# A change to a kernel

A Trainium2 kernel in raw Bass. Each change is traced through the code before it is run; then its result is given, and at the end why.

## The inputs

From the reference program:

~~~python
D_MODEL = 1024
BATCH = 1
SEQ = 512
DEPTH = 1
DEC_BATCH = 8
DEC_SEQ = 1
PAST_LEN = 4096
PAGE_SIZE = 128
CHUNK = 128
A_HEADS = 8
A_HEAD_DIM = D_MODEL // A_HEADS
A_WIDTH = A_HEADS * A_HEAD_DIM
B_HEAD_DIM = 64
B_HEADS = D_MODEL // B_HEAD_DIM
B_WIDTH = B_HEADS * B_HEAD_DIM
W_LORA = 64
A_LORA = 64
G_LORA = 128
SHIFT_WIDTH = 3 * B_WIDTH + W_LORA + A_LORA + G_LORA
OFF_U = 0
OFF_V = A_WIDTH
OFF_SHIFT = 2 * A_WIDTH
OFF_GATE_A = OFF_SHIFT + SHIFT_WIDTH
OFF_GATE_B = OFF_GATE_A + D_MODEL
IN_COLS = OFF_GATE_B + D_MODEL
N_GROUPS = 4
EXPERTS_PER_GROUP = 8
N_EXPERTS = N_GROUPS * EXPERTS_PER_GROUP
TOP_K = 2
D_EXPERT = 256
RMS_EPS = 1e-6
LN_EPS = 1e-5
GN_EPS = 64e-5
kernel_name = 'hybrid_sgu_rwkv7_hmoe_step'
~~~

The reference program's inputs, by name, type and shape:

~~~text
x_prompt: float32 [1, 512, 1024]
x_sample: float32 [8, 1, 1024]
state_wkv: float32 [1, 8, 16, 64, 64]
state_shift: float32 [1, 8, 3328]
norm_mix_w: float32 [1, 1024]
w_in: float32 [1, 1024, 7424]
sgu_ln_w: float32 [1, 8, 128]
sgu_ln_b: float32 [1, 8, 128]
sgu_w_s: float32 [1, 8, 128, 128]
sgu_b: float32 [1, 8, 128]
rwkv_mu: float32 [1, 3328]
w_lora_up: float32 [1, 64, 1024]
w_bias: float32 [1, 1024]
a_lora_up: float32 [1, 64, 1024]
a_bias: float32 [1, 1024]
g_lora_up: float32 [1, 128, 1024]
k_k: float32 [1, 1024]
k_a: float32 [1, 1024]
r_k: float32 [1, 16, 64]
lnx_w: float32 [1, 16, 64]
lnx_b: float32 [1, 16, 64]
proj_a: float32 [1, 1024, 1024]
proj_b: float32 [1, 1024, 1024]
w_out: float32 [1, 1024, 1024]
norm_ffn_w: float32 [1, 1024]
router_group: float32 [1, 1024, 4]
router_group_bias: float32 [1, 4]
router_expert: float32 [1, 1024, 32]
router_expert_bias: float32 [1, 32]
moe_w_gate: float32 [1, 32, 1024, 256]
moe_w_up: float32 [1, 32, 1024, 256]
moe_w_down: float32 [1, 32, 256, 1024]
norm_final_w: float32 [1024]
~~~

## The kernel

This version passes the check below. Parts that the changes do not touch are left out, as marked.

~~~python
import math
from contextlib import ExitStack
import concourse.bass as bass
from concourse import mybir
F32 = mybir.dt.float32
I32 = mybir.dt.int32
ALU = mybir.AluOpType
ACT = mybir.ActivationFunctionType
AX = mybir.AxisListType
P = 128
D = 1024
NK = D // P
TP = 512
TS = 8
T = TP + TS
TH = T // 2
NT = TP // P
HD = 64
NP = D // P
CH = 64
NC = TP // CH
G = 2
GP = NP // G
LEVELS = (2, 4, 8, 16, 32)
OFF_V = D
OFF_SHIFT = 2 * D
SHIFT = 3 * D + 256
NSH = SHIFT // P
OFF_GA = OFF_SHIFT + SHIFT
OFF_GB = OFF_GA + D
NE = 32
NG = 4
EG = NE // NG
DE = 256
CAP = P // 2
SLOTS = 7
SPARE = 26 % SLOTS
EXTRA = 2 * T // CAP
DECAY = -math.exp(-0.5)
RMS_EPS, LN_EPS, GN_EPS = 1e-6, 1e-5, 64e-5
VEC_NAMES = ("norm_mix_w", "w_bias", "a_bias", "k_k", "k_a", "r_k", "lnx_w", "lnx_b", "norm_ffn_w", "rwkv_mu")
VEC = {name: (n * NP, NSH if name == "rwkv_mu" else NP) for n, name in enumerate(VEC_NAMES)}
NVEC = (len(VEC_NAMES) - 1) * NP + NSH
class Steps:
    def __init__(self, eng, sem, base=0):
        self.eng, self.sem, self.n, self.base = eng, sem, 0, base
    def did(self, ins):
        ins.then_inc(self.sem, 1)
        self.n += 1
    def wait(self):
        self.eng.wait_ge(self.sem, self.base + self.n)
RSQRT_STEPS = 1 + 3 * 3
RKV_STEPS = 2 * (3 * 3 + 2 + 3 + 2)
GATING_STEPS = 2 * ((NT + 1) + (NT + 1) + RSQRT_STEPS + NT + 3 + 2)
def rsqrt(eng, step, y, x, t):
    bits = y.bitcast(I32)
    step.did(eng.tensor_scalar(bits, x.bitcast(I32), -0.5, float(0x5f3759df), ALU.mult, ALU.add))
    step.wait()
    for _ in range(3):
        step.did(eng.tensor_tensor(t, y, y, ALU.mult))
        step.wait()
        step.did(eng.scalar_tensor_tensor(out=t, in0=t, scalar=-0.5, in1=x, op0=ALU.mult, op1=ALU.mult))
        step.wait()
        step.did(eng.scalar_tensor_tensor(out=y, in0=t, scalar=1.5, in1=y, op0=ALU.add, op1=ALU.mult))
        step.wait()
def halves(ap):
    return ap[:, :, 0:TH]
def split(ap):
    return ap.rearrange("p (a t) -> p a t", a=2)
def vec(m, name):
    start, rows = VEC[name]
    return m.vecs[:, start:start + rows]
def open_phase(nc):
    ctx, sems = ExitStack(), []
    def sem(name):
        sems.append(nc.alloc_semaphore(name))
        return sems[-1]
    def close():
        nc.clear_and_free_semaphores(sems)
        nc.all_engine_barrier()
    ctx.callback(close)
    return ctx, (lambda n, s, d=F32: ctx.enter_context(nc.sbuf_tensor(n, s, d))), \
        (lambda n, s, d=F32: ctx.enter_context(nc.psum_tensor(n, s, d))), sem
def constants(eng, m, step, s_ident, wide, wide1t):
    def select(view, op, base, pattern, cm, fill):
        step.wait()
        step.did(eng.affine_select(out=view, in_=view, compare_op=op, fill=fill, base=base,
                                   pattern=pattern, channel_multiplier=cm))
    step.did(eng.memset(m.ident[:, :], 0.0))
    step.did(eng.memset(wide[:, :, :], 0.0))
    step.did(eng.memset(wide1t[:, :], 0.0))
# ... lines 92 to 94 left out
    step.did(eng.memset(m.causal[:, :], 1.0))
    select(m.ident[:, :], ALU.not_equal, 0, [[-1, P]], 1, 1.0)
    step.wait()
    eng.sem_inc(s_ident, 1)
# ... lines 99 to 117 left out
    for half in range(2):
        own = slice(HD * half, HD * (half + 1))
        step.did(eng.tensor_copy(m.levels[own, :, :], wide[own, :, own]))
        step.did(eng.tensor_copy(m.level1t[own, :], wide1t[own, own]))
        step.did(eng.tensor_copy(m.ident2[own, :], m.ident[own, own]))
    step.wait()
def phase_tokens(nc, m, a):
    ctx, sb, ps, sem = open_phase(nc)
    with ctx:
# ... lines 127 to 145 left out
        def _(eng):
            constants(eng, m, Steps(eng, s_const), s_ident, wide, wide1t)
        @block.sync
        def _(eng):
            for j in range(NT):
                eng.dma_start(x[:, j, :], a["x_prompt"][0, j * P:(j + 1) * P, :]).then_inc(s_x[j], 16)
            eng.dma_start(x[0:TS, NT, :], a["x_sample"][:, 0, :]).then_inc(s_x[NT], 16)
        @block.scalar
        def _(eng):
            for name, (start, n) in VEC.items():
                ap = m.flat[name]
                eng.dma_start(rows[start:start + n, :], ap.rearrange("(r c) -> r c", c=P)).then_inc(s_vec, 16)
            eng.dma_start(shift_rows[:, :], a["state_shift"][0]).then_inc(s_shift, 16)
            eng.wait_ge(s_zero, 1)
            for j in range(NT + 1):
                n = P if j < NT else TS
                eng.wait_ge(s_x[j], 16)
                if j:
                    eng.wait_ge(s_sq, j)
                eng.activation(sq[0:n, :], x[0:n, j, :], ACT.Square, accum_out=ms[0:n, j:j + 1]).then_inc(s_sq, 1)
# ... lines 166 to 188 left out
        def _(eng):
            eng.wait_ge(s_ident, 1)
            eng.wait_ge(s_vec, 16 * len(VEC))
            eng.transpose(psv[:, 0:NVEC], rows[0:NVEC, :], m.ident[0:NVEC, 0:NVEC]).then_inc(s_vt, 1)
            eng.wait_ge(s_shift, 16)
            for c in range(NSH):
                last = eng.transpose(pss[:, c * TS:(c + 1) * TS], shift_rows[:, c * P:(c + 1) * P], m.ident[0:TS, 0:TS])
            last.then_inc(s_st, 1)
            for j in range(NT + 1):
                n = P if j < NT else TS
                eng.wait_ge(s_scaled, j + 1)
                for h in range(2):
                    if j >= 2:
                        eng.wait_ge(s_xe, 2 * (j - 2) + h + 1)
                    for k in range(4):
                        kk = 4 * h + k
                        last = eng.transpose(psx[:, 2 * (j % 2) + h, k * n:(k + 1) * n], x[0:n, j, kk * P:(kk + 1) * P],
                                             m.ident[0:n, 0:n])
                    last.then_inc(s_xt, 1)
def shift_mix(eng, step, m, cols, diff, out, mu, prev):
    step.did(eng.tensor_tensor(diff[:, 0:TP], cols[:, 0:TP], cols[:, 1:TP + 1], ALU.subtract))
    step.did(eng.tensor_tensor(diff[:, TP:T], prev, cols[:, TP + 1:T + 1], ALU.subtract))
    step.wait()
    step.did(eng.scalar_tensor_tensor(out=out, in0=diff[:, :], scalar=mu, in1=cols[:, 1:T + 1],
                                      op0=ALU.mult, op1=ALU.add))
    step.wait()
def project(eng, out, weights, xT):
    for h in range(2):
        for k in range(NK):
            last = eng.matmul(out[:, h, 0:TH], weights[:, k, :], xT[:, k, h * TH:(h + 1) * TH],
                              start=(k == 0), stop=(k == NK - 1))
    return last
def w_cols(w_in, at):
    return w_in[0, :, at].rearrange("(k p) c -> p k c", p=P)
def phase_lora_inputs(nc, m, a):
    ctx, sb, ps, sem = open_phase(nc)
    with ctx:
# ... lines 226 to 238 left out
        def _(eng):
            for n in range(2):
                at = OFF_SHIFT + 3 * D + n * P
                eng.dma_start(w[:, n], w_cols(a["w_in"], slice(at, at + P))).then_inc(s_w[n], 16)
            eng.dma_start(ws[:, :, :], a["sgu_w_s"][0].rearrange("h t s -> t h s")).then_inc(s_ws, 16)
        @block.gpsimd
        def _(eng):
            eng.wait_ge(s_ws, 16)
            eng.affine_select(out=ws[:, :, :], in_=ws[:, :, :], compare_op=ALU.is_ge, fill=0.0, base=0,
                              pattern=[[0, NP], [-1, P]], channel_multiplier=1).then_inc(s_wm, 1)
        @block.tensor
        def _(eng):
            for n in range(2):
                eng.wait_ge(s_w[n], 16)
                project(eng, psp[:, n], w[:, n], m.xT).then_inc(s_p, 1)
            eng.wait_ge(s_wm, 1)
            for h in range(NP):
                last = eng.transpose(psw[:, h // 4, (h % 4) * P:(h % 4 + 1) * P], ws[:, h, :], m.ident[:, :])
            last.then_inc(s_wt, 1)
            eng.wait_ge(s_we, 1)
            eng.matmul(ps0[:, 0:NP], m.ones[0:1, :], m.wst[0:1, :, 0], start=True, stop=True).then_inc(s_wt, 1)
        @block.scalar
        def _(eng):
            for n in range(2):
                eng.wait_ge(s_p, n + 1)
                eng.activation(split(cols[:, n, 1:T + 1]), halves(psp[:, n]), ACT.Copy).then_inc(s_e, 1)
            eng.wait_ge(s_xs, 1)
            eng.activation(m.lora_in[0:HD, :], xs[0:HD, 0, :], ACT.Tanh)
            eng.activation(m.lora_in[HD:P, :], xs[HD:P, 0, :], ACT.Copy)
            eng.wait_ge(s_xs, 2)
            eng.activation(m.gate_in[:, :], xs[:, 1, :], ACT.Tanh, scale=0.5).then_inc(s_t, 1)
# ... lines 270 to 318 left out
            def load(slot, pair):
                for j in range(3):
                    eng.dma_start(w[:, slot, j], w_cols(a["w_in"], bass.ds(pair * P + (OFF_SHIFT + j * D), P)))\
                       .then_inc(s_w[slot], 16)
                eng.dma_start(lw[0:HD, slot, :], a["w_lora_up"][0, :, bass.ds(pair * P, P)]).then_inc(s_w[slot], 16)
                eng.dma_start(lw[HD:P, slot, :], a["a_lora_up"][0, :, bass.ds(pair * P, P)]).then_inc(s_w[slot], 16)
# ... lines 325 to 334 left out
                    def proj(j):
                        n = 3 * h + j
                        eng.wait_ge(s_cols, i * 6 + (n + 1))
                        project(eng, psp[n % 2], w[:, h, j], m.xT).then_inc(s_proj, 1)
                    def z(rows, s_out, s_free, v):
                        eng.wait_ge(s_free, i * 2 + v)
                        for half in range(2):
                            last = eng.matmul(psz[:, half, 0:TH], lw[rows, h, :], m.lora_in[rows, half * TH:(half + 1) * TH],
                                              start=True, stop=True)
                        last.then_inc(s_out, 1)
# ... lines 345 to 367 left out
                    def copy_cols(j):
                        eng.wait_ge(s_proj, i * 6 + (3 * h + j + 1))
                        eng.wait_ge(used[j], i * 2 + h + 1)
                        eng.activation(split(cols[j][:, 1:T + 1]), halves(psp[(3 * h + j) % 2]), ACT.Copy).then_inc(s_cols, 1)
                    def half_tanh(out, sem_in, free, bias, sem_out):
                        eng.wait_ge(sem_in, i * 2 + h + 1)
                        eng.wait_ge(free, i * 2 + h + 1)
                        eng.activation(split(out[:, :]), halves(psz), ACT.Tanh, scale=0.5,
                                       bias=m.half_bias[:, bias, bass.ds(i * 2 + h, 1)]).then_inc(sem_out, 1)
# ... lines 377 to 405 left out
                    def at(t):
                        return t[:, bass.ds(pair, 1), :].rearrange("p a t -> p (a t)")
                    def col(name, add=0):
                        return m.vecs[:, bass.ds(pair + (VEC[name][0] + add), 1)]
                    def shifted(j, out):
                        eng.wait_ge(s_cols, i * 6 + (3 * h + j + 3))
                        prev = m.shift_prev[:, bass.ds(pair + j * NP, 1), :].rearrange("p a t -> p (a t)")
                        shift_mix(eng, body, m, cols[j], diff, out, col("rwkv_mu", j * NP), prev)
                        last = m.shift_last[:, :, bass.ds(pair + j * NP, 1)].rearrange("p t a -> p (t a)")
                        eng.tensor_copy(last, cols[j][:, TP:T + 1]).then_inc(used[j], 1)
# ... lines 416 to 450 left out
def load_uv(eng, m, a, slot, h):
    for n, off in enumerate((OFF_V, 0)):
        eng.dma_start(m.w_uv[:, slot, n], w_cols(a["w_in"], slice(h * P + off, h * P + off + P))).then_inc(m.s_uv[slot], 16)
def phase_chunks(nc, m, a):
    ctx, sb, ps, sem = open_phase(nc)
    with ctx:
        pi = sb("ck_pi", [P, NP, CH])
        L = sb("ck_L", [P, NP, 2, P])
# ... lines 459 to 465 left out
        X = sb("ck_X", [P, NP, CH])
        Z = sb("ck_Z", [P, NP, CH])
        W = sb("ck_W", [P, NP, CH])
# ... lines 469 to 474 left out
        def pair_sems(name):
            return [sem(f"k_{name}{g}") for g in range(G)]
# ... lines 477 to 481 left out
        NL = len(LEVELS)
        block = ctx.enter_context(nc.Block())
        sto = v2[0:HD].rearrange("p n a t -> p n (a t)")
        def grp(g):
            return slice(g * GP, (g + 1) * GP)
        def b4(ap):
            return ap[:, 0:GP * P].rearrange("p (n c) -> p n c", c=P)
        def b64(ap):
            return ap[:, 0:GP * HD].rearrange("p (n c) -> p n c", c=HD)
        lo, hi = slice(0, HD), slice(HD, P)
        def own_blocks(eng, out, weights, moving, g):
            for n in range(GP):
                p = g * GP + n
                for rows in (lo, hi):
                    last = eng.matmul(out[rows, n, :], weights[rows, p, :], moving[rows, p, :], start=True, stop=True)
            return last
        def running(c, first, last):
            return m.cum[:, :, :].rearrange("p n (c t) -> p n c t", t=CH + 1)[:, :, bass.ds(c, 1), first:last]\
                .rearrange("p n a t -> p n (a t)")
        def after(c):
            return (c + 1) % NC
        def a_r_rows(eng, c, rows, which):
            at = bass.ds(c * CH, CH)
            eng.tensor_tensor(L[rows, :, which, 0:CH], m.kk[rows, :, at], running(c, 0, CH)[rows], ALU.mult).then_inc(s_ar, 1)
            eng.tensor_tensor(L[rows, :, which, CH:P], m.r[rows, :, at], running(c, 1, CH + 1)[rows], ALU.mult)\
               .then_inc(s_ar, 1)
        def b_k_rows(eng, c, rows):
            at = bass.ds(c * CH, CH)
            others = hi if rows == lo else lo
            eng.tensor_tensor(bk[rows, :, rows], m.br[rows, :, at], pi[rows, :, :], ALU.mult).then_inc(s_bk, 1)
            eng.tensor_tensor(bk[rows, :, others], m.k[rows, :, at], pi[rows, :, :], ALU.mult).then_inc(s_bk, 1)
        @block.tensor
        def _(eng):
            for n in range(3):
                last = eng.transpose(bank[1][2][0:3 * NSH, n * P:(n + 1) * P],
                                     m.shift_last[:, 3 * n:3 * n + 3, :].rearrange("p t c -> p (t c)"), m.ident[:, :])
            last.then_inc(s_sh, 1)
            eng.wait_ge(s_lw, 6)
            for n in range(6):
                for rows in (lo, hi):
                    last = eng.matmul(bank[1][3][rows, n * HD:(n + 1) * HD],
                                      W[rows, n, :], m.ident[rows, rows], start=True, stop=True)
            last.then_inc(s_sv, 1)
            for c in range(NC):
# ... lines 526 to 539 left out
                for g in range(G):
# ... lines 541 to 547 left out
                    for n in range(GP):
                        p = g * GP + n
                        eng.transpose(b4(b[2])[:, n, :], bk[:, p, :], m.ident[:, :])
                    for n in range(GP):
                        p = g * GP + n
                        last = eng.transpose(b4(b[3])[:, n, :], v2[:, p].rearrange("p a t -> p (a t)"), m.ident[:, :])
                    last.then_inc(s_tb[g], 1)
                for g in range(G):
# ... lines 556 to 558 left out
                    for n in range(GP):
                        for rows in (lo, hi):
                            last = eng.matmul(b64(b[0])[rows, n, :], nb[rows, g * GP + n, :], m.ident[rows, rows],
                                              start=True, stop=True)
                    last.then_inc(s_nt[g], 1)
# ... lines 564 to 615 left out
            for g in range(G):
                eng.wait_ge(s_s0[g], NC * 2 + 2)
                eng.wait_ge(s_y_e[g], NC * 2 + 2)
                for n in range(GP):
                    last = eng.transpose(b4(bank[g][2])[0:HD, n, :], st[:, g * GP + n, :], m.ident[:, :])
                last.then_inc(s_fin, 1)
        @block.scalar
# ... lines 623 to 627 left out
            def exponentials(c, n):
                eng.activation(pi[:, :, :], running(c, 1, CH + 1), ACT.Exp, scale=-1.0).then_inc(s_pi, 1)
                for half in range(2):
                    ins = eng.activation(v2[:, :, half, :], m.v[:, :, bass.ds(c * CH, CH)], ACT.Copy)
                ins.then_inc(s_v2, 1)
                eng.wait_ge(s_pi, n + 1)
                eng.activation(running(c, 0, CH + 1), running(c, 0, CH + 1), ACT.Exp).then_inc(s_px, 1)
# ... lines 635 to 770 left out
def phase_gating(nc, m, a):
    ctx, sb, ps, sem = open_phase(nc)
    with ctx:
# ... lines 774 to 815 left out
        def _(eng):
            def v_columns(h):
                eng.wait_ge(m.s_uv[h % 2], (h // 2) * 32 + 32)
                eng.wait_ge(s_gv, h + 1)
                project(eng, psv, w[:, h % 2, 0], m.xT).then_inc(s_pv, 1)
            def turn_v(h):
                eng.wait_ge(s_gv, h + 2)
                eng.wait_ge(s_ve, h + 1)
                for c in range(NT):
                    eng.transpose(pst[:, c * P:(c + 1) * P], gv[:, c * P:(c + 1) * P], m.ident[:, :])
                eng.transpose(psx[0:TS, 0:P], gv[:, TP:T], m.ident[:, :]).then_inc(s_t, 1)
            def u_columns(h):
                eng.wait_ge(s_gu, h + 1)
                project(eng, psu, w[:, h % 2, 1], m.xT).then_inc(s_pu, 1)
            def spatial(h):
                eng.wait_ge(s_vn, h + 1)
                eng.wait_ge(s_ya, h + 1)
                for c in range(NT):
                    eng.matmul(pss[:, c * P:(c + 1) * P], vn[:, c, :], m.wst[:, h, :], start=True, stop=True)
                eng.transpose(psw[:, 0:TS], vn[0:TS, NT, :], m.ident[0:TS, 0:TS]).then_inc(s_sp, 1)
            v_columns(0)
            for h in range(NP):
# ... lines 838 to 846 left out
            def gelu_v(h):
                eng.wait_ge(s_pv, h + 1)
                eng.activation(split(gv[:, :]), halves(psv), ACT.Gelu_apprx_tanh).then_inc(s_gv, 1)
# ... lines 850 to 912 left out
def load_merge(eng, m, a, n):
    c = slice(n % NP * P, n % NP * P + P)
    gate, proj = (OFF_GA, "proj_a") if n < NP else (OFF_GB, "proj_b")
    eng.dma_start(m.w_merge[:, n % 4, 0], w_cols(a["w_in"], slice(gate + c.start, gate + c.stop))).then_inc(m.s_merge[n % 4], 16)
    eng.dma_start(m.w_merge[:, n % 4, 1], w_cols(a[proj], c)).then_inc(m.s_merge[n % 4], 16)
def phase_merge(nc, m, a):
    ctx, sb, ps, sem = open_phase(nc)
    with ctx:
# ... lines 921 to 952 left out
        def pairs(c):
            return (2 * c, 2 * c + 1) if 0 <= c < NP // 2 else ()
        def by_pair(ap):
            return ap[:, 0:NP * TS].rearrange("p (n b) -> p n b", b=TS)
        @block.sync
        def _(eng):
            eng.dma_start(gl[:, :], a["g_lora_up"][0]).then_inc(s_gl, 16)
            eng.dma_start(m.gf[:, :], a["norm_ffn_w"].partition_broadcast(P).rearrange("p l d -> p (l d)")).then_inc(m.s_rt, 16)
            for name, cols in (("group", slice(0, NG)), ("expert", slice(NG, NG + NE))):
                eng.dma_start(m.rt[:, :, cols], a["router_" + name][0].rearrange("(k p) c -> p k c", p=P)).then_inc(m.s_rt, 16)
# ... lines 963 to 976 left out
        def _(eng):
            def lora(p):
                eng.wait_ge(s_og, p)
                for half in range(2):
                    last = eng.matmul(psl[:, half, 0:TH], gl[:, p * P:(p + 1) * P], m.gate_in[:, half * TH:(half + 1) * TH],
                                      start=True, stop=True)
                last.then_inc(s_l, 1)
            for n in range(2 * NP):
# ... lines 985 to 996 left out
                if n == 5:
                    eng.wait_ge(s_ys, 1)
                    for rows in (lo, hi):
                        last = eng.matmul(psn[0][rows, 0:HD], ys[rows, :], m.ident[rows, rows], start=True, stop=True)
                    last.then_inc(s_yst, 1)
                if n == 6:
# ... lines 1003 to 1052 left out
            def do(ins):
                step.did(ins)
                step.wait()
# ... lines 1056 to 1074 left out
            def normed(p):
                y = m.r[:, p, 0:TP]
                do(eng.scalar_tensor_tensor(out=y, in0=y, scalar=math.sqrt(HD), in1=var[:, p // 2 % 2, p % 2],
                                            op0=ALU.mult, op1=ALU.mult))
                do(eng.scalar_tensor_tensor(out=y, in0=y, scalar=vec(m, "lnx_w")[:, p:p + 1], in1=m.bonus[:, p, 0:TP],
                                            op0=ALU.mult, op1=ALU.add))
                eng.scalar_tensor_tensor(out=y, in0=y, scalar=vec(m, "lnx_b")[:, p:p + 1], in1=og[:, p, 0:TP],
                                         op0=ALU.add, op1=ALU.mult).then_inc(s_yb, 1)
# ... lines 1083 to 1128 left out
        def _(eng):
            eng.wait_ge(s_ybs, 1)
            step = Steps(eng, s_pool)
            def do(ins):
                step.did(ins)
                step.wait()
            step.did(eng.tensor_tensor(m.S[:, :, :], m.S[:, :, :], over_i(wd), ALU.mult))
            do(eng.tensor_tensor(T1, over_j(sa[:, :]), over_i(b), ALU.mult))
            do(eng.tensor_tensor(m.S[:, :, :], m.S[:, :, :], T1, ALU.add))
            do(eng.tensor_tensor(T1, over_j(v), over_i(k), ALU.mult))
            eng.tensor_tensor(m.S[:, :, :], m.S[:, :, :], T1, ALU.add).then_inc(s_sdone, 1)
def load_gate_up(eng, m, a, x, expert):
    for n, src in enumerate((a["moe_w_gate"], a["moe_w_up"])):
        eng.dma_start(m.wgu[x][:, n], src[0, bass.ds(expert, 1)].rearrange("a (p k) f -> p (a k) f", p=P))\
           .then_inc(m.s_gate_up[x], 16)
def load_down(eng, m, a, x, expert):
    eng.dma_start(m.wd[x][:, :, :], a["moe_w_down"][0, bass.ds(expert, 1)].rearrange("a (k p) c -> p (a k) c", p=P))\
       .then_inc(m.s_down[x], 16)
EMPTY = 1 << 14
PITCH = 1 << 10
def phase_tail(nc, m, a):
    ctx, sb, ps, sem = open_phase(nc)
    NTT = NT + 1
    NL = NG + NE
    with ctx:
        w_hi = sb("tl_w", [P, NK // 2 * D])
        x2w = sb("tl_x2", [P, NT, D])
        x2s = sb("tl_x2s", [P, D])
        xnT_all = sb("tl_xnT", [P, 2 * NK * P])
# ... lines 1158 to 1194 left out
        psA = ps("tl_psA", [P, 2, 512])
        psB = ps("tl_psB", [P, 2, 512])
        psT = ps("tl_psT", [P, 2, 512])
        psC = ps("tl_psC", [P, 2, 512])
        psr, psl = psC[:, 0, :], psC[:, 1, :]
        pso = (psA, psB)
        psg = (psA[:, 0, :], psA[:, 1, :])
        psd = (psB[:, 0, :], psB[:, 1, :])
        psh = psr
        ranks_of = psl[:, 0:(NTT + 1) * NE].rearrange("p (t e) -> p t e", e=NE)
# ... lines 1205 to 1224 left out
        m.wgu += [as_slot(m.w_lo[:, :]), as_slot(m.mg_flat[:, 0:2 * NK * DE]), as_slot(w_hi[:, :])]
        m.wd += [x2w[:, 0:2, :], x2w[:, 2:4, :], xnT_all[:, :].rearrange("p (k c) -> p k c", c=D)]
        fx = m.w_lo[:, :].rearrange("p (j d) -> p j d", d=D)
        fy = [t[:, 0:4 * D].rearrange("p (j c d) -> p j c d", j=2, c=2) for t in m.wide[0:2]]
        fys, fxs = m.wd[0], m.wd[1][0:TS, 0, :]
        diag = w_hi[:, 0:4 * P].rearrange("p (j c s) -> p j c s", j=2, c=2)
        junk = w_hi[:, D:3 * D].rearrange("p (n d) -> p n d", d=D)
        gf = m.gf
        square_out = {0: xn[:, 1, :], NT: xn[:, 1, :], 1: xn[:, 2, :], 2: xn[:, 3, :], 3: xnT_all[:, 0:D]}
        s_x = [sem(f"o_in{j}") for j in range(NTT)]
# ... lines 1235 to 1258 left out
        def x2(j):
            return x2w[:, j, :] if j < NT else x2s[0:TS, :]
        def passes(eng):
            eng.wait_ge(s_passes, 1)
            return eng.value_load(m.passes[0:1, 0:1], min_val=1, max_val=EXTRA)
        @code.sync
        def _(eng):
            eng.dma_start(w_parts[1], a["w_out"][0, NK // 2 * P:D].rearrange("(k p) c -> p k c", p=P)).then_inc(s_w, 16)
            for j in range(NT):
                eng.dma_start(x2w[:, j, :], a["x_prompt"][0, j * P:(j + 1) * P, :]).then_inc(s_x[j], 16)
            eng.dma_start(x2s[0:TS, :], a["x_sample"][:, 0, :]).then_inc(s_x[NT], 16)
            for x in range(4):
# ... lines 1271 to 1305 left out
            eng.dma_start(fxs, m.d_x2[TP:T, :]).then_inc(s_fx, 16)
            eng.dma_start(gf[:, :], a["norm_final_w"].partition_broadcast(P)).then_inc(s_fx, 16)
            eng.wait_ge(s_y[0], n * 16 + NE // 2 * 16)
            eng.wait_ge(s_y[1], NE // 2 * 16)
# ... lines 1310 to 1319 left out
            eng.wait_ge(s_out, 16 * NTT)
        @code.gpsimd
        def _(eng):
            eng.iota(pr[:, :], [[-1, NE]], base=NE, channel_multiplier=0, allow_small_or_imprecise_dtypes=True).then_inc(s_io, 1)
            eng.iota(nth[:, :], [[1, EXTRA]], base=0, channel_multiplier=0, allow_small_or_imprecise_dtypes=True).then_inc(s_io, 1)
            eng.iota(slots, [[1, CAP]], base=0, channel_multiplier=0, allow_small_or_imprecise_dtypes=True).then_inc(s_io, 1)
            for j, i in at.items():
                eng.iota(val[:, :, i], [[PITCH, 2]], base=j * P - EMPTY, channel_multiplier=1,
                         allow_small_or_imprecise_dtypes=True).then_inc(s_io, 1)
            eng.memset(xidx[:, :], EMPTY).then_inc(s_io, 1)
            for t in (oh, rk, top, logits, member, pg):
                eng.memset(t[tuple([slice(None)] * len(t.shape))], 0.0).then_inc(s_io, 1)
            def gather(p):
                eng.indirect_dma_start(out=xg[:, p % 2, :], out_offset=None, in_=m.d_tok,
                                       in_offset=bass.IndirectOffsetOnAxis(ap=gidx[:, p:p + 1], axis=0),
                                       bounds_check=T - 1, oob_is_err=False).then_inc(s_in[p % 2], 16)
            def scatter(x, rows):
                eng.indirect_dma_start(out=m.d_y2, out_offset=bass.IndirectOffsetOnAxis(ap=rows, axis=0),
                                       in_=yo[:, x, :], in_offset=None, bounds_check=4 * PITCH - 1, oob_is_err=False)\
                   .then_inc(s_y[x], 16)
            def scatter_block(k):
                eng.wait_ge(s_yo, k + 1)
                scatter(k % 2, sidx[:, k:k + 1])
            for j in range(NTT):
                eng.wait_ge(s_tok[j], 16)
            eng.wait_ge(s_list, 1)
            gather(0)
            gather(1)
            eng.wait_ge(s_t, 1)
            gather(2)
            eng.wait_ge(s_list, 2)
            for p in range(1, NE // 2 + 1):
                eng.wait_ge(s_t, p + 1)
                if p + 2 <= NE // 2:
                    if p + 2 == NE // 2:
                        eng.wait_ge(s_list_x, 1)
                    gather(p + 2)
                if p > 1:
                    scatter_block(2 * p - 3)
                scatter_block(2 * p - 2)
            scatter_block(NE - 1)
            n = passes(eng)
            with eng.Fori(0, n) as q:
                eng.wait_ge(s_now, q * 2 + 1)
                eng.sem_inc(s_gate, 1)
                eng.indirect_dma_start(out=xg[0:CAP, 0, :], out_offset=None, in_=m.d_tok,
                                       in_offset=bass.IndirectOffsetOnAxis(ap=gidx_now[0:CAP, 0:1], axis=0),
                                       bounds_check=T - 1, oob_is_err=False).then_inc(s_in[0], 16)
                eng.wait_ge(s_now, q * 2 + 2)
                eng.wait_ge(s_yo, q + (NE + 1))
                eng.sem_inc(s_gate, 1)
                scatter(0, sidx_now[:, 0:1])
            eng.wait_ge(s_in[0], n * 16 + (NE // 4 + 1) * 16)
            eng.sem_inc(s_gate, 1)
            step = Steps(eng, s_fstep)
            for i, j in enumerate(final):
                col = slice(i, i + 1)
                eng.wait_ge(s_fsq, i + 1)
                step.did(eng.tensor_scalar(fms[:, col], fms[:, col], 1.0 / D, RMS_EPS, ALU.mult, ALU.add))
                step.wait()
                x, y, t = fms[:, col], rstd[:, col], half[:, col]
                step.did(eng.tensor_scalar(y.bitcast(I32), x.bitcast(I32), -0.5, float(0x5f3759df), ALU.mult, ALU.add))
                step.wait()
                for _ in range(3):
                    step.did(eng.tensor_tensor(t, y, y, ALU.mult))
                    step.wait()
                    step.did(eng.tensor_tensor(t, t, x, ALU.mult))
                    step.wait()
                    step.did(eng.tensor_scalar(t, t, -0.5, 1.5, ALU.mult, ALU.add))
                    step.wait()
                    step.did(eng.tensor_tensor(y, y, t, ALU.mult))
                    step.wait()
                eng.sem_inc(s_frs, 1)
        @code.tensor
        def _(eng):
            def out_part(j, part):
                w = w_parts[part]
                for h in range(2):
                    for k in range(NK // 2):
                        last = eng.matmul(pso[j % 2][:, h, :], m.mg[:, part * NK // 2 + k, j * P:(j + 1) * P],
                                          w[:, k, h * 512:(h + 1) * 512],
                                          start=(part == 0 and k == 0), stop=(part == 1 and k == NK // 2 - 1))
                last.then_inc((s_lo, s_o)[part], 1)
            def out_sample():
                for part, w in enumerate(w_parts):
                    for k in range(NK // 2):
                        for q in range(4):
                            last = eng.matmul(psl[32 * q:32 * q + TS, 0:256], m.mg[:, part * NK // 2 + k, TP:T],
                                              w[:, k, q * 256:(q + 1) * 256], start=(part == 0 and k == 0),
                                              stop=(part == 1 and k == NK // 2 - 1), tile_position=(0, 32 * q),
                                              skip_group_check=True)
                last.then_inc(s_os, 1)
            def turn_tile(j):
                eng.wait_ge(s_x2, nth_of[j])
                if j:
                    eng.wait_ge(s_te, j)
                for k in range(4):
                    last = eng.transpose(psT[:, 0, k * P:(k + 1) * P], x2w[:, j, k * P:(k + 1) * P], m.ident[:, :])
                last.then_inc(s_t1, 1)
                if j:
                    eng.wait_ge(s_te2, j)
                for k in range(4):
                    last = eng.transpose(psT[:, 1, k * P:(k + 1) * P], x2w[:, j, (4 + k) * P:(5 + k) * P], m.ident[:, :])
                last.then_inc(s_t2, 1)
            def turn_sample():
                eng.wait_ge(s_x2, nth_of[NT])
                for k in range(NK):
                    last = eng.transpose(turned_s[:, k, :], x2s[0:TS, k * P:(k + 1) * P], m.ident[0:TS, 0:TS])
                last.then_inc(s_ts, 1)
            def scores(j):
                if j < NT:
                    eng.wait_ge(s_te, j + 1)
                    eng.wait_ge(s_te2, j + 1)
                else:
                    eng.wait_ge(s_tes, 1)
                for k in range(NK):
                    last = eng.matmul(psr[0:size[j], j * NL:(j + 1) * NL], xnT[:, j % 2, k, :] if j < NT else xnTs[:, k, :],
                                      m.rt[:, k, :], start=(k == 0), stop=(k == NK - 1))
                return last
            def rank_tile(j):
                n, i = size[j], at[j]
                return eng.matmul(ranks_of[:, i, :], m.below[0:n, :], member[0:n, i, :], start=(i == 0), stop=False,
                                  skip_group_check=True)
            def count_tile(j):
                n, i = size[j], at[j]
                return eng.matmul(ranks_of[:, i + 1:NTT + 1, :], m.ones[0:n, :],
                                  member[0:n, i, :].unsqueeze(1).to_broadcast([n, NTT - i, NE]), start=False, stop=False,
                                  skip_group_check=True)
            def list_tile(j):
                n = size[j]
                for c in range(2):
                    for rows in halves_of:
                        last = eng.matmul(psl[rows, 256:256 + 2 * NE], at_slot[0:n, at[j], c, :], at_list[0:n, at[j], c, :],
                                          start=False, stop=False, skip_group_check=True)
                return last
            eng.wait_ge(m.s_w_out, 16)
            out_part(0, 0)
            eng.wait_ge(s_w, 16)
            out_part(0, 1)
            out_sample()
            out_part(1, 0)
            out_part(1, 1)
            turn_tile(0)
            turn_sample()
            out_part(2, 0)
            out_part(2, 1)
            eng.wait_ge(s_rts, 1)
            eng.wait_ge(s_tes, 1)
            scores(0)
            scores(NT).then_inc(s_r, 1)
            turn_tile(1)
            out_part(3, 0)
            turn_tile(2)
            eng.wait_ge(s_lg, 2)
            scores(1)
            eng.wait_ge(s_mb, 1)
            rank_tile(0)
            count_tile(0)
            rank_tile(NT).then_inc(s_rank, 1)
            scores(2).then_inc(s_r, 1)
            out_part(3, 1)
            eng.wait_ge(s_slot, 1)
            count_tile(NT)
            list_tile(0)
            list_tile(NT)
            eng.wait_ge(s_mb, 2)
            for j in (1, 2):
                rank_tile(j)
                count_tile(j)
            turn_tile(3)
            eng.wait_ge(s_lg, 4)
            scores(3).then_inc(s_r, 1)
            eng.wait_ge(s_mb, 3)
            rank_tile(3).then_inc(s_rank, 1)
            eng.wait_ge(s_slot, 2)
            for j in (1, 2, 3):
                last = list_tile(j)
            last.then_inc(s_listed, 1)
            eng.wait_ge(s_list, 2)
            count_tile(3).then_inc(s_tot, 1)
            def turn(at):
                for kk in range(NK):
                    last = eng.transpose(psT[:, kk // 4, (kk % 4) * P:(kk % 4 + 1) * P], xg[:, at, kk * P:(kk + 1) * P],
                                         m.ident[:, :])
                last.then_inc(s_t, 1)
            def gate_up(x, at, slots_of, out):
                w = m.wgu[x].rearrange("p n k (h f) -> p k n h f", h=2)
                for kk in range(NK):
                    for h, rows in enumerate(halves_of):
                        last = eng.matmul(psg[out][rows, 0:DE].rearrange("s (n f) -> s n f", n=2),
                                          xgT[:, at, kk, slots_of], w[:, kk, :, h, :], start=(kk == 0), stop=(kk == NK - 1))
                last.then_inc(s_gu, 1)
            def turn_h(out):
                eng.transpose(psh[:, 0:P], sg[:, out, :], m.ident[:, :]).then_inc(s_ht, 1)
            def down(x, out):
                for kk in range(DE // P):
                    for h, rows in enumerate(halves_of):
                        last = eng.matmul(psd[out][rows, :], hT[:, out, kk, :], m.wd[x][:, kk, h * 512:(h + 1) * 512],
                                          start=(kk == 0), stop=(kk == DE // P - 1))
                last.then_inc(s_down, 1)
            def turn_pair(p):
                eng.wait_ge(s_in[p % 2], 16 * (p // 2 + 1))
                if p:
                    eng.wait_ge(s_xgT, 2 * p)
                turn(p % 2)
            def down_block(k):
                eng.wait_ge(s_hte, k + 1)
                eng.wait_ge(m.s_down[k % SLOTS], 16 * (k // SLOTS + 1))
                if k >= 2:
                    eng.wait_ge(s_yo, k - 1)
                down(k % SLOTS, k % 2)
            eng.wait_ge(s_te, NT)
            eng.wait_ge(s_te2, NT)
            turn_pair(0)
            for k in range(NE):
                eng.wait_ge(s_xgT, 2 * (k // 2) + 2)
                eng.wait_ge(m.s_gate_up[k % SLOTS], 32 * (k // SLOTS + 1))
                if k >= 2:
                    eng.wait_ge(s_h, k - 1)
                gate_up(k % SLOTS, k // 2 % 2, halves_of[k % 2], k % 2)
                if k % 2 == 0:
                    turn_pair(k // 2 + 1)
                if k:
                    down_block(k - 1)
                eng.wait_ge(s_h, k + 1)
                if k:
                    eng.wait_ge(s_hte, k)
                turn_h(k % 2)
                if k == 4:
                    eng.wait_ge(s_over, 1)
                    for j in range(NTT):
                        for c in range(2):
                            for rows in halves_of:
                                last = eng.matmul(psl[rows, 320:320 + 2 * EXTRA], at_slot_x[0:size[j], c, at[j], :],
                                                  at_list_x[0:size[j], c, at[j], :],
                                                  start=False, stop=False, skip_group_check=True)
                    last.then_inc(s_listed_x, 1)
            down_block(NE - 1)
            n = passes(eng)
            with eng.Fori(0, n) as q:
                eng.wait_ge(s_xgT, q * 2 + (NE + 2))
                eng.wait_ge(m.s_gate_up[SPARE], q * 32 + 160)
                eng.wait_ge(s_h, q + NE)
                gate_up(SPARE, 0, halves_of[0], 0)
                eng.wait_ge(s_h, q + (NE + 1))
                eng.wait_ge(s_hte, q + NE)
                turn_h(0)
                eng.wait_ge(s_hte, q + (NE + 1))
                eng.wait_ge(m.s_down[SPARE], q * 16 + 80)
                eng.wait_ge(s_yo, q + NE)
                down(SPARE, 0)
                eng.wait_ge(s_in[0], q * 16 + (NE // 4 + 2) * 16)
                turn(0)
            def kept(ps2, j):
                for h in range(2):
                    eng.matmul(ps2[:, h, :], m.ident[:, :], fx[:, j, h * 512:(h + 1) * 512], start=True, stop=False,
                               skip_group_check=True)
            def combined(ps2, j):
                eng.wait_ge(s_fy[j], 16)
                for c in range(2):
                    for h in range(2):
                        last = eng.matmul(ps2[:, h, :], diag[:, j // 2, c, :], fy[j // 2][:, j % 2, c, h * 512:(h + 1) * 512],
                                          start=False, stop=(c == 1), skip_group_check=True)
                last.then_inc(s_fp, 1)
            eng.wait_ge(s_fx, 16 * (NT + 2))
            eng.wait_ge(s_diag, 1)
            kept(psA, 0)
            eng.wait_ge(s_xgT, n * 2 + (NE + 2))
            kept(psT, 2)
            combined(psA, 0)
            combined(psT, 2)
        @code.scalar
        def _(eng):
            def square(j):
                n, i = size[j], nth_of[j]
                eng.wait_ge(s_x2, i)
                if i > 1:
                    eng.wait_ge(s_sq, i - 1)
                eng.activation(square_out[j][0:n, :], x2(j), ACT.Square, accum_out=ms[0:n, i - 1:i]).then_inc(s_sq, 1)
            def store(j):
                n, i = size[j], nth_of[j]
                eng.wait_ge(s_xn, i)
                eng.dma_start(m.d_tok[j * P:j * P + n, :], xn[0:n, j, :]).then_inc(s_tok[j], 16)
                eng.dma_start(m.d_x2[j * P:j * P + n, :], x2(j)).then_inc(s_keep[j], 16)
            def evacuate(j, half, s_from, s_to):
                eng.wait_ge(s_from, j + 1)
                if j >= 2:
                    eng.wait_ge(s_r, j - 1)
                eng.activation(xnT[:, j % 2, 4 * half:4 * half + 4, :], psT[:, half, :].rearrange("p (k t) -> p k t", t=P),
                               ACT.Copy).then_inc(s_to, 1)
            eng.wait_ge(s_zero, 1)
            for j in (0, NT):
                store(j)
                square(j)
            evacuate(0, 0, s_t1, s_te)
            evacuate(0, 1, s_t2, s_te2)
            store(1)
            square(1)
            square(2)
            evacuate(1, 0, s_t1, s_te)
            evacuate(1, 1, s_t2, s_te2)
            store(2)
            evacuate(2, 0, s_t1, s_te)
            evacuate(2, 1, s_t2, s_te2)
            eng.wait_ge(s_r, 2)
            square(3)
            evacuate(3, 0, s_t1, s_te)
            evacuate(3, 1, s_t2, s_te2)
            store(3)
            eng.wait_ge(s_d, 1)
            eng.activation(gx[:, :, :], gx[:, :, :], ACT.Exp).then_inc(s_exp, 1)
            eng.wait_ge(s_e, 1)
            eng.activation(top[:, 1, :], top[:, 1, :], ACT.Exp).then_inc(s_exp, 1)
            def rows(at):
                eng.activation(xgT[:, at, 0:4, :], psT[:, 0, :].rearrange("p (k s) -> p k s", s=P), ACT.Copy).then_inc(s_xgT, 1)
            def silu(out, scale):
                eng.activation(sg[:, out, :], psg[out][:, 0:P], ACT.Silu, scale=scale).then_inc(s_sg, 1)
            def hidden(out):
                eng.activation(hT[:, out, :, :], psh[:, 0:P].rearrange("p (k s) -> p k s", s=CAP), ACT.Copy).then_inc(s_hte, 1)
# ... lines 1639 to 1661 left out
            def square_final(i, src, r):
                eng.activation(junk[0:r, i % 2, :], src, ACT.Square, accum_out=fms[0:r, i:i + 1]).then_inc(s_fsq, 1)
# ... lines 1664 to 1679 left out
        def _(eng):
            step = Steps(eng, s_step)
            def do(ins):
                step.did(ins)
                step.wait()
            eng.memset(fms[:, :], 1.0)
            eng.memset(ms[:, :], 1.0).then_inc(s_zero, 1)
            def add(j):
                eng.wait_ge(s_x[j], 16)
                if j < NT:
                    eng.wait_ge(s_o, j + 1)
                    row = x2w[:, j, :].rearrange("p (h c) -> p h c", h=2)
                    eng.tensor_tensor(row, pso[j % 2][:, :, :], row, ALU.add).then_inc(s_x2, 1)
                else:
# ... lines 1694 to 1701 left out
            def stats(first, last):
                cols = slice(first, last)
                eng.wait_ge(s_sq, last)
                do(eng.tensor_scalar(ms[:, cols], ms[:, cols], 1.0 / D, RMS_EPS, ALU.mult, ALU.add))
                rsqrt(eng, step, rstd[:, cols], ms[:, cols], half[:, cols])
            def weighted(j):
                n = size[j]
                eng.wait_ge(s_x2, nth_of[j])
                eng.tensor_tensor(xn[0:n, j, :].rearrange("s (k p) -> s p k", p=P), x2(j).rearrange("s (p k) -> s p k", k=NK),
                                  gf[0:n, :].rearrange("s (p k) -> s p k", k=NK), ALU.mult).then_inc(s_xn, 1)
            def choose(group):
                first, count = at[group[0]], len(group)
# ... lines 1714 to 1723 left out
                def pick(src, best, order_of, scratch, width, out, op):
                    full = [P, count, width]
                    do(eng.tensor_reduce(best, src, AX.X, ALU.max))
                    if count == 1:
                        do(eng.scalar_tensor_tensor(out=scratch[:, 0, :], in0=src[:, 0, :], scalar=best, in1=order_of,
                                                    op0=ALU.is_ge, op1=ALU.mult))
                    else:
                        do(eng.tensor_tensor(scratch, src, best.unsqueeze(2).to_broadcast(full), ALU.is_ge))
                        do(eng.tensor_tensor(scratch, scratch, order_of.unsqueeze(1).to_broadcast(full), ALU.mult))
                    do(eng.tensor_reduce(most, scratch, AX.X, ALU.max))
                    do(eng.tensor_tensor(out, scratch, most.unsqueeze(2).to_broadcast(full), op))
# ... lines 1735 to 1812 left out
            def rows(at):
                eng.tensor_copy(xgT[:, at, 4:8, :], psT[:, 1, :].rearrange("p (k s) -> p k s", s=P)).then_inc(s_xgT, 1)
            def product(out, scale):
                eng.scalar_tensor_tensor(out=sg[:, out, :], in0=psg[out][:, P:2 * P], scalar=scale, in1=sg[:, out, :],
                                         op0=ALU.mult, op1=ALU.mult).then_inc(s_h, 1)
            def result(out):
                eng.tensor_copy(yo[:, out, :], psd[out]).then_inc(s_yo, 1)
            def result_block(k):
                eng.wait_ge(s_down, k + 1)
                if k >= 2:
                    eng.wait_ge(s_y[k % 2], 16 * (k // 2))
                result(k % 2)
                if k == 26:
                    eng.sem_inc(s_d_free, 1)
            def weights():
                eng.wait_ge(s_exp, 2)
                do(eng.tensor_reduce(pg[:, :], gx[:, :, :], AX.X, ALU.add))
                do(eng.scalar_tensor_tensor(out=pg[:, :], in0=top[:, 1, :], scalar=1.0, in1=pg[:, :], op0=ALU.add, op1=ALU.mult))
                do(eng.reciprocal(m.weight[:, 0, :], pg[:, :]))
                do(eng.tensor_tensor(m.weight[:, 1, :], m.weight[:, 0, :], top[:, 1, :], ALU.mult))
# ... lines 1833 to 1867 left out
            def extra_indices():
                eng.wait_ge(s_listed_x, 1)
                step.did(eng.tensor_copy(slot_rs[:, NE:NE + EXTRA], lists_x_rs))
                step.did(eng.tensor_scalar(xidx[:, 0:EXTRA], lists_x, float(EMPTY), None, ALU.add))
                for h, rows in enumerate(halves_of):
                    step.did(eng.tensor_scalar(sidx[rows, NE:NE + EXTRA], lists_x[rows, :], 2.0, float(2 * EMPTY + h),
                                               ALU.mult, ALU.add))
                step.wait()
                do(eng.tensor_scalar(xidx[:, 0:EXTRA], xidx[:, 0:EXTRA], -1 - PITCH, None, ALU.bitwise_and))
                eng.tensor_copy(gidx[:, NE // 2:NE // 2 + 1], xidx[:, 0:1]).then_inc(s_list_x, 1)
# ... lines 1878 to 1895 left out
            for d, j in enumerate((0, 2)):
                for c in range(2):
                    step.did(eng.tensor_scalar(diag[:, d, c, :], m.ident[:, :], m.weight[:, c, at[j]:at[j] + 1], None, ALU.mult))
            step.wait()
            eng.sem_inc(s_diag, 1)
# ... lines 1901 to 1914 left out
            def sum_up(j):
                n = size[j]
                dst = fx[:, j, :] if j < NT else fxs
                eng.wait_ge(s_fy[j], 16)
                for c in range(2):
                    y = fy[j // 2][:, j % 2, c, :] if j < NT else fys[0:TS, c, :]
                    last = eng.scalar_tensor_tensor(out=dst, in0=y, scalar=m.weight[0:n, c, at[j]:at[j] + 1], in1=dst,
                                                    op0=ALU.mult, op1=ALU.add)
                    if c == 0:
                        do(last)
                last.then_inc(s_fs, 1)
            def scaled(i, src, dst, gain):
                n = size[final[i]]
                eng.wait_ge(s_frs, i + 1)
                eng.scalar_tensor_tensor(out=dst, in0=src, scalar=rstd[0:n, i:i + 1], in1=gain, op0=ALU.mult, op1=ALU.mult)\
                   .then_inc(s_fo, 1)
# ... lines 1931 to 1933 left out
            sum_up(1)
            scaled(0, fxs, fxs, gf[0:TS, :])
            scaled(1, psA[:, :, :], by_half(fx[:, 0, :]), by_half(gf[:, :]))
            scaled(2, fx[:, 1, :], fx[:, 1, :], gf[:, :])
            sum_up(3)
            scaled(3, psT[:, :, :], by_half(fx[:, 2, :]), by_half(gf[:, :]))
            scaled(4, fx[:, 3, :], fx[:, 3, :], gf[:, :])
INPUTS = ('x_prompt', 'x_sample', 'state_wkv', 'state_shift', 'norm_mix_w', 'w_in', 'sgu_ln_w', 'sgu_ln_b', 'sgu_w_s',
          'sgu_b', 'rwkv_mu', 'w_lora_up', 'w_bias', 'a_lora_up', 'a_bias', 'g_lora_up', 'k_k', 'k_a', 'r_k', 'lnx_w',
          'lnx_b', 'proj_a', 'proj_b', 'w_out', 'norm_ffn_w', 'router_group', 'router_group_bias', 'router_expert',
          'router_expert_bias', 'moe_w_gate', 'moe_w_up', 'moe_w_down', 'norm_final_w')
OUTPUTS = (("y_prompt", (1, TP, D)), ("y_sample", (TS, 1, D)), ("new_wkv_prompt", (1, 1, 2 * NP, HD, HD)),
# ... lines 1946 to 1949 left out
def build(nc, a):
# ... lines 1951 to 1953 left out
    m.d_tok = nc.dram_tensor("d_tok", (T, D), F32, kind="Internal").ap()
    m.d_x2 = nc.dram_tensor("d_x2", (T, D), F32, kind="Internal").ap()
    m.d_y2 = nc.dram_tensor("d_y2", (4 * PITCH, D // 2), F32, kind="Internal").ap()
    def scope(side="left"):
        ctx = ExitStack()
        return ctx, lambda name, shape, dt=F32: ctx.enter_context(nc.sbuf_tensor(name, shape, dt, side=side))
    whole, sb = scope()
    with whole:
        m.s_merge = [whole.enter_context(nc.semaphore(f"s_merge{x}")) for x in range(4)]
        m.s_uv = [whole.enter_context(nc.semaphore(f"s_uv{x}")) for x in range(2)]
        m.s_S = whole.enter_context(nc.semaphore("s_S"))
        m.s_rt = whole.enter_context(nc.semaphore("s_rt"))
        m.s_w_out = whole.enter_context(nc.semaphore("s_w_out"))
        m.s_gate_up = [whole.enter_context(nc.semaphore(f"s_gate_up{x}")) for x in range(SLOTS)]
        m.s_down = [whole.enter_context(nc.semaphore(f"s_down{x}")) for x in range(SLOTS)]
        m.ident, m.below, m.ones = (sb(n, [P, P]) for n in ("ident", "below", "ones"))
        m.vecs = sb("vecs", [P, NVEC])
        m.weight = sb("weight", [P, 2, NT + 1])
# ... lines 1972 to 1977 left out
        with mixer:
# ... lines 1979 to 2000 left out
            m.ya = mixer.enter_context(nc.sbuf_tensor("ya", [P, NP, T], F32))
            m.S = mixer.enter_context(nc.sbuf_tensor("S", [P, HD, HD], F32))
            m.w_merge = mixer.enter_context(nc.sbuf_tensor("w_merge", [P, 4, 2, NK, P], F32))
# ... lines 2004 to 2009 left out
            m.rb = right("rb", [P, NG + NE])
            m.gf = right("gf", [P, D])
            m.w_lo = right("w_lo", [P, NK // 2 * D])
            m.w_out_lo = m.w_lo[:, :].rearrange("p (k c) -> p k c", c=D)
# ... lines 2014 to 2022 left out
def kernel(**inputs):
# ... lines 2024 to 2028 left out
    for name in INPUTS:
        arrays[f"in_{name}"] = _np.ascontiguousarray(inputs[name])
        a[name] = nc.dram_tensor(f"in_{name}", arrays[f"in_{name}"].shape, F32, kind="ExternalInput").ap()
    for name, shape in OUTPUTS:
        a[name] = nc.dram_tensor(f"out_{name}", shape, F32, kind="ExternalOutput").ap()
# ... lines 2034 to 2037 left out
~~~

## The check

Each version is built for the chip and then run in the instruction-level simulator with its race detector on. The run must end, and the outputs must be finite and agree with the reference within bounds. A version can fail by a data race, a semaphore race, a deadlock, NaN or inf, wrong values, a read of memory that it has not written, or a refusal by the build. The simulator fills memory that was never written with NaN and refuses most reads of bytes that still belong to an earlier tile. The race detector takes semaphore waits and drains, with what follows from them, as order. Queue order serves between TensorE's matmuls and transposes, except in the row-tile case below; on another engine it does not order a compute instruction's write after an earlier compute instruction's read, whatever the distance. It also counts as data races, when nothing orders them, two engines on one PSUM bank and 32-partition quadrant, reads included; two matmuls from different row tiles of one tiling mode into one bank and quadrant; and two Pool instructions in which different Q7 cores both read or both write the same 16 partitions, the cores being counted from each operand's start partition. A wait on an engine's compute instruction covers its earlier compute instructions. Most reads of SBUF or PSUM bytes last written under another tensor's name are refused, padding included.

## Change 1, to the kernel above

~~~diff
--- before.py
+++ after.py
@@ -1452,6 +1452,9 @@
                         last = eng.matmul(psl[rows, 256:256 + 2 * NE], at_slot[0:n, at[j], c, :], at_list[0:n, at[j], c, :],
                                           start=False, stop=False, skip_group_check=True)
                 return last
+            def keep_busy(times):
+                for _ in range(times):
+                    eng.matmul(psB[:, 0, :], m.ident[:, :], x2w[:, 2, 0:512], start=True, stop=True)
             eng.wait_ge(m.s_w_out, 16)
             out_part(0, 0)
             eng.wait_ge(s_w, 16)
@@ -1489,6 +1492,7 @@
             turn_tile(3)
             eng.wait_ge(s_lg, 4)
             scores(3).then_inc(s_r, 1)
+            keep_busy(4)
             eng.wait_ge(s_mb, 3)
             rank_tile(3).then_inc(s_rank, 1)
             eng.wait_ge(s_slot, 2)
@@ -1497,6 +1501,7 @@
             last.then_inc(s_listed, 1)
             eng.wait_ge(s_list, 2)
             count_tile(3).then_inc(s_tot, 1)
+            keep_busy(4)
             def turn(at):
                 for kk in range(NK):
                     last = eng.transpose(psT[:, kk // 4, (kk % 4) * P:(kk % 4 + 1) * P], xg[:, at, kk * P:(kk + 1) * P],
~~~

### Trace

1. The diff, hunk by hunk.
- Hunk 1 defines `keep_busy`: TensorE matmuls into `psB[:, 0, :]` (bank 0 of `tl_psB`, also `pso[1][:, 0, :]` and `psd[0]`), stationary `m.ident`, moving `x2w[:, 2, 0:512]`, no wait, no increment.
- Hunk 2 calls `keep_busy(4)` after `scores(3).then_inc(s_r, 1)`.
- Hunk 3 calls `keep_busy(4)` after `count_tile(3).then_inc(s_tot, 1)`.

2. Legality. The output is 128 partitions by 512 fp32, 2048 bytes, exactly one bank. Both inputs are fp32 SBUF tensors of 128 partitions. Nothing is allocated. `m.ident` is written in `constants`, in an earlier phase. `x2w[:, 2, :]` is loaded by `dma_start(x2w[:, j, :], ...)` and rewritten by `add(2)`; `turn_tile(2)` waits on `s_x2` at `nth_of[2]` before either call, so the bytes read have a writer under that name.

3. Who uses `psB` before hunk 2? `pso[j % 2]` with j = 1 and 3. `out_part(3, 0)` starts the group, `out_part(3, 1)` ends it and raises `s_o` to 4. VectorE reads it in `add(3)`: `wait_ge(s_o, j + 1)`, then `tensor_tensor(row, pso[j % 2][:, :, :], row, ALU.add).then_inc(s_x2, 1)`.

4. Can the first `keep_busy` overwrite tile 3's sum before `add(3)` reads it? `turn_tile(3)` precedes it on TensorE and opens with `eng.wait_ge(s_x2, nth_of[j])`. The definition of `nth_of` is left out. Its use is printed: the transposes of `x2w[:, 3, ...]` read the output of `add(3)` behind this wait, as do `square` and `weighted`, and `ms[0:n, i - 1:i]` numbers the tiles 1 to 5 in the order 0, NT, 1, 2, 3. The increment sits on the very instruction that reads `psB`, so this wait orders that read before the new writes. The accumulation group is finished by then.

5. Who uses bank 0 of `psB` afterwards? `down(0, 0)` writes `psd[0]` with `start=(kk == 0)`. It follows the second `keep_busy` on TensorE; the Trainium skill, page "PSUM — Partial Sum Buffer", states that matmuls start and complete in program order. Both use K = 128, so no differing row tiles arise. The page also warns that a start flag clears the written-bits of one bank only: `psl` and `psr` lie in `psC`, so the open `start=False` groups of `rank_tile` and `list_tile` keep their bits. `down` overwrites partitions 0 to 63 and 64 to 127, each with its own start, and `result(0)` reads only after `s_down` reaches 1. No junk survives.

6. Who writes `x2w[:, 2, :]` later? `m.wd += [x2w[:, 0:2, :], x2w[:, 2:4, :], ...]` makes it a weight slot. With `SLOTS = 7` and three appended, the slots are 4, 5, 6; `for x in range(4):` on the sync engine agrees with four earlier ones. So `x2w[:, 2:4, :]` is `m.wd[5]`, the destination of `load_down` for expert 5, which `down_block(5)` awaits with `m.s_down[5]` at 16.

7. Is that DMA ordered after the new reads? The sync lines that issue it (1271 to 1305) are left out, so its waits are not printed. The printed lines give the readers that the passing version had to clear: the transposes of `turn_tile(2)` and `turn_tile(3)` (signalled by `s_t1`, `s_t2`, then `s_te`, `s_te2` at 4), `square` (`s_sq`), `weighted` (`s_xn`) and `store` (`s_keep`). All TensorE readers among these come before `scores(3)`; both `keep_busy` calls come after it.

8. Which signals cover the new reads? A wait on a later TensorE matmul or transpose covers earlier ones. For hunk 2 these are `s_rank` at 2, `s_listed`, `s_tot`. For hunk 3 `s_tot` is raised one instruction too early; the first covering increment is `s_t` from `turn_pair(0)`, then `s_gu`. In the other direction, TensorE waits on `m.s_down[5]` only at `down_block(5)`, long after both calls. So the write is ordered only if the sync engine holds the first fill of slot 5 until something following `turn_pair(0)`. No printed data dependency asks for that: the first fill needs only the readers of step 7. Refills of other slots, from expert 7 on, do depend on the expert loop, but expert 5 is needed before them.

9. Neighbours and counts. No semaphore value changes, so every wait is met as before and no cycle arises. `scores(3)` and `count_tile(3)` write `psC`, other banks than the new output. The junk values are finite.

10. Weighing. The PSUM side closes on `wait_ge(s_x2, nth_of[j])` and on TensorE's matmul order. The SBUF side stays open: eight new reads of `x2w[:, 2, 0:512]` carry no increment, the bytes are a printed DMA destination, and no printed line orders the two; the second call is the more exposed. The detector goes by missing order, not by timing, and wrong values cannot follow because the product is discarded. The forecast is a data race between the `keep_busy` read and the load into `m.wd[5]`; a pass needs a late wait in the omitted sync lines.

Verdict before the run: it fails with a data race (chance of passing: 20 in 100).

### Result

The version failed with a data race.

~~~text
RaceCondition: Single-core race (core 0)
WRITE(tl_x2) without proper synchronization with prior op READ(tl_x2) which is PE instruction #4493, but this WRITE is only synchronized with PE instructions through #4471. The current op is SDMA packets on HWDGE queue of SP (qSPDynamicHW) engines 0,1,2,3,4,5,6,7,8,9,10,11,12,13,14,15 (#142 on engine 0).
Prior Instruction I-7533 :  PE Matmult out=[dt.float32@tl_psB_set:[[1024, 128], [1, 512]]] in=[dt.float32@tl_x2_set+2048:[[4096, 128], [1, 512]], dt.float32@ident_set:[[128, 128], [1, 128]]] start_tensor_calc=True stop_tensor_calc=True tile_size=(128, 128) tile_position=(0, 0) 
Current Instruction I-6676 :  SP DMACopy wait:S[o_xn]>=5 out=[dt.float32@tl_x2_set+2048:[[4096, 128], [1024, 2], [1, 1024]]] in=[dt.float32@in_moe_w_down_set+1310720:[[1024, 128], [131072, 2], [1, 1024]]] queue=qSPDynamicHW mode=Copy oob_is_err=True cce_op=AluOpType.bypass single_packet=False ant_dge_precooked=True  update:S[s_down5]+=16
~~~

## Trying a fix

Steps 6 to 8 found it: offset 1310720 is 5 * 256 * 1024, so I-6676 loads expert 5 into `x2w[:, 2:4, :]` after `o_xn` >= 5, synchronized with PE instructions through #4471 but not with the `keep_busy` read #4493. The moving operand must be one that is never reloaded: `m.ident`.

~~~diff
--- before.py
+++ after.py
@@ -1455,5 +1455,6 @@
             def keep_busy(times):
                 for _ in range(times):
-                    eng.matmul(psB[:, 0, :], m.ident[:, :], x2w[:, 2, 0:512], start=True, stop=True)
+                    eng.matmul(psB[:, 0, :].rearrange("p (n c) -> p n c", c=P), m.ident[:, :],
+                               m.ident[:, :].unsqueeze(1).to_broadcast([P, 4, P]), start=True, stop=True)
             eng.wait_ge(m.s_w_out, 16)
             out_part(0, 0)
~~~

Both calls then read only `m.ident`, written in `constants` and read throughout the tail, so no weight load can meet them. The repeated view covers 4 * 128 = 512 columns, as before, and follows the broadcast form of `count_tile`. No count or allocation changes. The PSUM side stays as in steps 4 and 5. The risks left are a refusal of the view and an unprinted user of `psB`; both look small. Chance of passing: 92 in 100.

The patched version passed the check.

The run confirms that without the `x2w` read the race is gone, and that the repeated view builds; the patched version was not run on a chip. The patch cures the fault: the DMA and the filler share no SBUF bytes, and no wait is added. All eight matmuls stay, at 512 columns; given up is only real activations as the moving operand. The operand did not have to be one that is never reloaded, as the try says: by the rule, holding the load until after the last filler read would also order the two, but that was not run. Neither call was tested alone.

## Why change 1 failed

The rule comes from the message: a DMA write must be ordered by waits after each earlier TensorE read of its bytes. The cover it reports lies past the transposes of `turn_tile(2)` and `turn_tile(3)`, which protected the same DMA in the passing kernel.

Only the checker objects (chip not run): a read damages no weights, and `down` overwrites the product in `psd[0]` with `start=(kk == 0)` before `result` reads it.

The trace in hindsight. Steps 6 to 8 decided it: step 6 found the alias and step 8 the uncovered reads.

Step 8 says TensorE waits on `m.s_down[5]` "only at `down_block(5)`". It also waits at k = 12, 19 and 26, and in the loop, since `SPARE` = 26 % 7 = 5; all are later, so the finding stands.

Step 4 inferred `nth_of`, step 6 the slot number, and steps 7 and 8 the DMA's waits, all from left-out lines. The message confirms slot 5 and expert 5 and shows no late wait. The patched version keeps the `psB` writes, so the detector accepts steps 4 and 5.

To carry over. When filler matmuls are added, follow every alias of their SBUF input to later DMA writers, and check that each such DMA is ordered after the last filler matmul that reads its bytes, by a wait on a TensorE increment carried by that matmul, by a later matmul or transpose or by a later explicit drain, or by a wait on another engine that has itself waited for such an increment. This holds even though the product is discarded.
